# A change to a kernel

A Trainium2 kernel in raw Bass. Each change is traced through the code before it is run; then its result is given, and at the end why.

## The inputs

From the reference program:

~~~python
D_MODEL = 1024
BATCH = 1
SEQ = 512
DEPTH = 1
CHUNK = 64
GMLP_BLOCK = 128
GMLP_GROUPS = 4
GMLP_WIDTH = D_MODEL
GMLP_GROUP_DIM = GMLP_WIDTH // GMLP_GROUPS
SB_HEADS = 16
SB_HEAD_DIM = 64
SB_WIDTH = SB_HEADS * SB_HEAD_DIM
SB_QBLOCK = 128
D_FF = 2816
N_BRANCHES = 2
D_IN = 2 * GMLP_WIDTH + 3 * SB_WIDTH + N_BRANCHES * D_MODEL
EPS = 1e-6
HEAD_DIM = 64
N_SWA_HEADS = 8
N_SWA_KV = 2
WINDOW = 128
BLOCK = 128
N_DSA_HEADS = 4
N_IDX_HEADS = 4
IDX_DIM = 64
TOPK_MAX = 256
N_MEM_HEADS = 4
MEM_LEN = 256
N_BRANCH = 3
D_FF_2 = 4 * D_MODEL
ROPE_THETA = 10000.0
SWA_WIDTH = N_SWA_HEADS * HEAD_DIM
SWA_KV_WIDTH = N_SWA_KV * HEAD_DIM
DSA_WIDTH = N_DSA_HEADS * HEAD_DIM
MEM_WIDTH = N_MEM_HEADS * HEAD_DIM
IN_SPLITS = (SWA_WIDTH, SWA_KV_WIDTH, SWA_KV_WIDTH,
             DSA_WIDTH, HEAD_DIM, HEAD_DIM,
             N_IDX_HEADS * IDX_DIM, IDX_DIM, N_IDX_HEADS,
             MEM_WIDTH, N_BRANCH * D_MODEL)
D_IN_2 = sum(IN_SPLITS)
_drawn_inputs = setup_inputs
def setup_inputs(seed=0):
    out = dict(first_inputs(seed))
    for name, value in second_inputs(seed + 1).items():
        if name != "x":
            out[name + "_2"] = value
    return out
def setup_inputs(seed=0):
    import zlib
    import numpy as np
    out = dict(_drawn_inputs(seed))
    spreads = {}
    factors = {'b_gate': 4.069,
     'gmlp_ln_g': 3.45,
     'gmlp_ln_b': 3.111,
     'g_mix_2': 4.772,
     'b_gate_2': 28.043,
     'sinks_2': 64.0,
     'g_mem_2': 8.0,
     'g_mlp_2': 8.763,
     'g_final_2': 8.246}
    for name, (base, spread) in spreads.items():
        noise = np.random.default_rng([zlib.crc32(name.encode()), seed]).standard_normal(out[name].shape)
        drawn = base * np.exp(spread * noise) if base else spread * noise
        out[name] = __import__('jax').numpy.asarray(drawn.astype(out[name].dtype))
    for name, factor in factors.items():
        out[name] = (out[name] * factor).astype(out[name].dtype)
    return out
~~~

## The kernel

This version passes the check below. Parts that the changes do not touch are left out, as marked.

~~~python
from contextlib import ExitStack
import concourse.bass as bass
from concourse import mybir
from concourse.alu_op_type import AluOpType as ALU
ACT = mybir.ActivationFunctionType
AX = mybir.AxisListType
F32 = mybir.dt.float32
FR = mybir.dt.float32r
I32 = mybir.dt.int32
P = 128
BANK = 512
HD = 64
EPS = 1e-6
SCALE = HD ** -0.5
MASKED = -1e30
OUT_OF_REACH = -1e37
TAKEN = -3e38
ROUND = 1.5 * 2.0 ** 23
TWO_PI = (6.28125, 1.9350051879882812e-03, 3.0199159819567e-07)
PI = 3.1415925
CREDIT = ("pv_done", "wT_copied", "o_copied")
class Tally:
    def __init__(self):
        self.steps, self.i, self.per = dict.fromkeys(CREDIT, 1), None, {}
    def now(self, key, add=0):
        per = self.per.get(key, 0)
        return self.i * per + (self.steps.get(key, 0) + add) if per else self.steps.get(key, 0) + add
    def next(self, key, by=1):
        assert self.i is None or key in self.per, key
        self.steps[key] = self.steps.get(key, 0) + by
        return self.now(key)
    def unit(self):
        u = self.next("unit") - 1
        c, per = self.steps["unit"] - 1, self.per.get("unit", 0)
        assert per % 2 == 0
        landed = self.i * (16 * per) + 32 * (c // 2 + 1) if per else 32 * (c // 2 + 1)
        return u, c % 2, landed
    def loop(self, eng, turns, **per):
        return _Loop(self, eng, turns, per)
class _Loop:
    def __init__(self, tally, eng, turns, per):
        self.t, self.turns, self.per = tally, turns, per
        self.ctx = eng.Fori(0, turns)
    def __enter__(self):
        self.t.i, self.t.per = self.ctx.__enter__(), self.per
        self.before = dict(self.t.steps)
        return self.t.i
    def __exit__(self, *a):
        t = self.t
        if a[0] is None:
            made = {k: n - self.before.get(k, 0) for k, n in t.steps.items()}
            assert {k: n for k, n in made.items() if n} == self.per, (made, self.per)
            for k, n in self.per.items():
                t.steps[k] = self.before.get(k, 0) + n * self.turns
        t.i, t.per = None, {}
        return self.ctx.__exit__(*a)
def build(nc, A, out):
    D, S = A["x"].shape[2], A["x"].shape[1]
    KT, TT = D // P, S // P
    M_LEN = A["mem_2"].shape[1]
    PCOLS = 1732
    V_S, K_D, V_D, Q_I, K_I, W_I, Q_M = 640, 1024, 1088, 1152, 1408, 1472, 1476
    KDUP = PCOLS
    TILE_COLS = [0, 128, 256, 384, 768, 896, Q_I, Q_I + 128, Q_M, Q_M + 128] + [KDUP + P * j for j in range(4)]
    QS, QD, QI, QM, KS, KD, KI = 0, 4, 6, 8, 10, 12, 13
    ROWS = [("ff1_norm", 8), ("mix_norm", 8), ("ff2_norm", 8), ("g_mix_2", 8), ("g_mem_2", 8),
            ("g_mlp_2", 8), ("b_gate", 16), ("b_gate_2", 24)]
    COL = {name: sum(r for _, r in ROWS[:j]) for j, (name, _) in enumerate(ROWS)}
    NCOLS = sum(r for _, r in ROWS)
    HALVES_FF2, HALVES_MLP = 70, 138
    OB = [P * b * (b + 1) // 2 for b in range(TT)]
    ctx = ExitStack()
    with ctx:
        def sb(name, shape, dt=F32):
            return ctx.enter_context(nc.sbuf_tensor(name, shape, dt))
        def sem(name):
            return ctx.enter_context(nc.semaphore(name))
        x = sb("resid", [P, TT, D])
        h_hi = sb("h_hi", [P, KT, S], FR)
        h_lo = sb("h_lo", [P, KT, S], FR)
# ... lines 81 to 83 left out
        tmp = sb("tmp", [P, 2, 2, BANK])
# ... lines 85 to 88 left out
        before, after = wsT[:, 0, :], wsT[:, 1, :]
# ... lines 90 to 93 left out
        SS, VAR, REC, ROOT, NEW, R = (stat[:, 4 * j:4 * j + 4] for j in range(6))
# ... lines 95 to 99 left out
        def layout(gap, *tensors):
            with ExitStack() as c:
                if gap:
                    c.enter_context(nc.sbuf_tensor("gap_" + tensors[0][0], [P, gap], F32))
                return [c.enter_context(nc.sbuf_tensor(n, s, d)) for n, s, d in tensors]
        T16 = KT * S
        hid_hi, hid_lo, rows, mem_tok = layout(
            0, ("hid_hi", [P, 16, S], FR), ("hid_lo", [P, 16, S], FR), ("rows", [P, D], F32),
            ("mem_tok", [P, 2, D], F32))
# ... lines 109 to 133 left out
        ps = ctx.enter_context(nc.psum_tensor("ps", [P, 8, BANK], F32))
        x_in = sem("x_in")
        const_in = sem("const_in")
        rows_in = sem("rows_in")
# ... lines 138 to 142 left out
        half_freed = sem("half_freed")
        prod_ready = sem("prod_ready")
        acthi_ready = sem("acthi_ready")
        operand_ready = sem("operand_ready")
# ... lines 147 to 155 left out
        out_ready = sem("out_ready")
# ... lines 157 to 187 left out
        def kpn(name):
            return A[name][0].rearrange("(k p) n -> p k n", p=P)
        JOBS, CHOICE = [], []
# ... lines 191 to 198 left out
        EARLY = [0, 0, 1, 1, 1, 1, 0] + [0, 1, 1, 1, 1, 1, 0] + [0, 1, 1, 1, 0, 1, 1] + [1, 0, 1, 1, 1]
        LATE = [0, 0, 1, 1, 1, 1, 1] + [0, 0, 1, 1, 1, 1, 2] + [0, 0, 1, 0, 2, 1, 1] + [1, 2, 1, 1, 1]
        DONE = [8 + sum(EARLY[:j]) + sum(LATE[:j]) for j in range(len(JOBS) + 1)]
        GROUPS_BETWEEN = 6
        assert DONE[-1] == 8 * GROUPS_BETWEEN and all(8 * g in DONE for g in range(1, GROUPS_BETWEEN))
        def heads_of(kind, c):
            if kind in ("chosen", "index"):
                return [(2 * c + e, BANK * e) for e in range(2)]
            return [(4 * c + g, BANK * (g % 2) + 256 * (g // 2)) for g in range(4)]
        block = ctx.enter_context(nc.Block())
        @block.sync
        def _(sp):
            n = Tally()
            def unit(parts):
                u, slot, _ = n.unit()
                if n.i is not None or u >= 2:
                    sp.wait_ge(lo_ready, u - 1)
                for dst, src in parts(raw[:, slot]):
                    sp.dma_start(dst, src).then_inc(raw_ready[slot], 16)
            def slabs(w, k0, m, c0, width=BANK):
                a = (m + 1) // 2
                unit(lambda r: [(r[:, 0:a, 0:width], w[:, k0:k0 + a, bass.ds(c0, width)]),
                                (r[:, a:m, 0:width], w[:, k0 + a:k0 + m, bass.ds(c0, width)])])
            def gate_up(name, c0):
                gate, up = kpn(name + "_w_gate"), kpn(name + "_w_up")
                for k0 in (0, 4):
                    unit(lambda r: [(r[:, :, 0:256], gate[:, k0:k0 + 4, bass.ds(c0, 256)]),
                                    (r[:, :, 256:512], up[:, k0:k0 + 4, bass.ds(c0, 256)])])
            def groups(name, turns, c0, width=BANK, k0=0, kt=KT):
                w = kpn(name)
                with n.loop(sp, turns, unit=kt // 4) as i:
                    for k in range(k0, k0 + kt, 4):
                        slabs(w, k, 4, i * width + c0, width)
            def ffn(name, first):
                down = kpn(name + "_w_down")
                if first:
                    gate_up(name, 0)
                with n.loop(sp, 8 - first, unit=2) as i:
                    gate_up(name, i * 256 + 256 * first)
                groups(name + "_w_down", 2, 0, kt=16)
                with n.loop(sp, 3, unit=2) as i:
                    gate_up(name, i * 256 + 2048)
                with n.loop(sp, 2, unit=2) as i:
                    for k0 in (16, 19):
                        slabs(down, k0, 3, i * BANK)
# ... lines 244 to 269 left out
            for t in range(TT):
                sp.wait_ge(out_ready, TT + t + 1)
                sp.dma_start(out[0, t * P:(t + 1) * P, :], x[:, t, :]).then_inc(stored, 16)
            sp.wait_ge(stored, 16 * TT)
        @block.gpsimd
        def _(pool):
# ... lines 276 to 296 left out
            n.next("half_freed", 30 + 28)
            pool.wait_ge(half_freed, n.now("half_freed"))
            pool.memset(before, 1.0).then_inc(made, 1)
            pool.memset(after, 0.0).then_inc(made, 1)
# ... lines 301 to 306 left out
            def stage_qk(to, tile):
                pool.tensor_copy(to[:, 0, :], qT[:, tile(1), :]).then_inc(pair_ready, 1)
                pool.tensor_copy(to[:, 1, :], kT[:, tile(1), :]).then_inc(pair_ready, 1)
            def stage_v(to, tile):
                pool.wait_ge(pv_done, n.now("pv_done"))
                pool.tensor_copy(to[:, 2, :].rearrange("p (t c) -> p t c", t=TT),
                                 v_tok[:, :, tile(P)]).then_inc(v_ready, 1)
            def diagonals(hh):
                for b in range(TT):
                    pool.wait_ge(sig_ready, n.next("sig_ready"))
                    w = beta[:, hh, OB[b] + P * b:OB[b] + P * b + P]
                    pool.tensor_tensor(w, w, before, ALU.mult).then_inc(masked_ready, 1)
# ... lines 319 to 336 left out
            pool.wait_ge(half_freed, HALVES_FF2)
            pool.dma_start(rows[:], A["final_norm"].partition_broadcast(P)).then_inc(rows_in, 16)
            pool.dma_start(mem_tok[:], A["mem_2"][0].rearrange("(t p) d -> p t d", p=P)).then_inc(rows_in, 16)
            pool.dma_start(freq, A["inv_freq"].partition_broadcast(P)).then_inc(rows_in, 16)
            pool.memset(swa_mask, 0.0).then_inc(masks_made, 1)
            pool.wait_ge(masks_made, 1)
# ... lines 343 to 357 left out
            pool.wait_ge(half_freed, HALVES_MLP)
            pool.dma_start(rows[:], A["g_final_2"].partition_broadcast(P)).then_inc(rows_in, 16)
        @block.tensor
        def _(pe):
            n = Tally()
            def three(out_, w, a, weights_first, first, last):
                (wh, wl), (ah, al) = w, a
                for j, (p, q) in enumerate(((wh, ah), (wh, al), (wl, ah))):
                    lhs, rhs = (p, q) if weights_first else (q, p)
                    mm = pe.matmul(out_, lhs, rhs, start=first and j == 0, stop=last and j == 2)
                return mm
            def group(act, units, weights_first, width=BANK, first_group=False, operands=()):
                k, kt = 0, sum(units)
                for j, m in enumerate(units):
# ... lines 372 to 375 left out
                    for s in range(m):
                        for b in range(4):
                            if k == 0 and b in (0, 2) and not first_group:
                                pe.wait_ge(half_freed, n.now("half_freed", -1 if b == 0 else 0))
                            wc = slice(b * P, (b + 1) * P) if weights_first else slice(0, width)
                            ac = slice(0, S) if weights_first else slice(b * P, (b + 1) * P)
# ... lines 382 to 389 left out
                n.next("half_freed", 2)
            def groups(turns, act, units, weights_first, width=BANK, new=()):
                operands = fresh(*new)
                with n.loop(pe, turns, unit=len(units), half_freed=2):
                    group(act, units, weights_first, width, operands=operands)
            def fresh(*new):
                before = n.now("operand_ready")
                if new:
                    n.next("operand_ready", new[-1])
                return [before + k for k in new]
            def norm_transposes(tiles):
                for t in range(tiles):
                    pe.wait_ge(xn_ready, n.next("xn_ready"))
                    for k in range(KT):
                        tr = pe.transpose(ps[:, k, t * P:(t + 1) * P],
                                          tmp[:, t % 2, k // 4, (k % 4) * P:(k % 4 + 1) * P], ident[:])
                    tr.then_inc(xn_used, 1)
            h = (h_hi, h_lo)
            hid = (hid_hi, hid_lo)
            def ffn(first):
                norm_transposes(TT)
                if first:
                    group(h, (4, 4), True, first_group=True, operands=fresh(4, 8))
                    groups(7, h, (4, 4), True)
                else:
                    groups(8, h, (4, 4), True, new=(4, 8))
                groups(2, hid, (4, 4, 4, 4), False, new=(2, 4, 6, 8))
                groups(3, h, (4, 4), True)
                groups(2, hid, (3, 3), False, new=(2, 3))
            pe.wait_ge(made, 3)
            pe.wait_ge(const_in, 16 * (len(ROWS) + 9))
            pe.transpose(ps[:, 4, 0:NCOLS], col_rows[0:NCOLS, :], ident[0:NCOLS, 0:NCOLS]).then_inc(pv_done, 1)
            for g in range(4):
                tr = pe.transpose(ps[:, 5, g * P:(g + 1) * P], ws_raw[:, g, :], ident[:])
            tr.then_inc(cols_tr, 1)
            pe.wait_ge(cols_ready, 2)
            ffn(True)
            norm_transposes(TT)
# ... lines 428 to 442 left out
            groups(2, (ya_hi, ya_lo), (4, 4), True, new=(2, 4))
            pe.wait_ge(half_freed, n.now("half_freed"))
            def logits1(c, hh, first=False):
                if hh == 0:
                    pe.wait_ge(pair_ready, n.next("pair_ready", 2))
                half = slice(HD * hh, HD * hh + HD)
                for b in range(TT):
                    if not first:
                        pe.wait_ge(sig_ready, n.next("sig_ready"))
                    pe.matmul(ps[:, 4 + b, 0:P * (b + 1)], pairs[c][half, 0, b * P:(b + 1) * P],
                              pairs[c][half, 1, 0:P * (b + 1)], start=True, stop=True).then_inc(z_ready, 1)
            def transposes1(hh):
                pe.wait_ge(wT_copied, n.now("wT_copied"))
                n.next("wT_copied")
                for b in range(TT):
                    pe.wait_ge(w_ready, n.next("w_ready"))
                    for s in range(b + 1):
                        bank, col = ((0, b), (1, b - 1), (2, b - 2), (2, 2))[s]
                        tr = pe.transpose(ps[:, bank, col * P:(col + 1) * P],
                                          beta[:, hh, OB[b] + s * P:OB[b] + (s + 1) * P], ident[:])
                tr.then_inc(wT_ready, 1)
            def values1(c, hh, behind):
                pe.wait_ge(wT_copied, n.now("wT_copied", -behind))
                if hh == 0:
                    pe.wait_ge(v_ready, n.next("v_ready"))
                    pe.wait_ge(o_copied, n.now("o_copied"))
                    n.next("o_copied")
                for s, at in enumerate((0, 512, 896, 1152)):
                    mm = pe.matmul(ps[HD * hh:HD * hh + HD, 3, s * P:S],
                                   pairs[c][:, 2, s * P + HD * hh:s * P + HD * hh + HD],
                                   wT[:, at:at + S - s * P], start=s == 0, stop=s == TT - 1,
                                   skip_group_check=True)
                mm.then_inc(pv_done, 1)
# ... lines 476 to 486 left out
                    logits1(*heads4[g + 1])
                transposes1(g % 2)
                values1(*heads4[g - 1], 1)
            values1(*heads4[3], 0)
            pe.wait_ge(o_copied, n.now("o_copied"))
            groups(2, h, (4, 4), True)
            groups(2, h, (4, 4), True, new=(1, 2))
            groups(2, (m_hi, m_lo), (4, 4), False, new=(2, 4))
            ffn(False)
            norm_transposes(M_LEN // P)
            operands = fresh(4, 8)
            for j in range(2):
                u, slot, _ = n.unit()
                pe.wait_ge(lo_ready, u + 1)
                pe.wait_ge(operand_ready, operands[j])
                for s in range(4):
                    k = 4 * j + s
                    for b in range(4):
                        if k == 0 and b in (0, 2):
                            pe.wait_ge(half_freed, n.now("half_freed", -1 if b == 0 else 0))
                        keys = b < 2
                        wc = slice(b * P, (b + 1) * P) if keys else slice(256, 512)
                        ac = slice(0, M_LEN) if keys else slice((b - 2) * P, (b - 1) * P)
                        mm = three(ps[:, b, 0:256], (w_hi[:, slot, s, wc], w_lo[:, slot, s, wc]),
                                   (h_hi[:, k, ac], h_lo[:, k, ac]), keys, k == 0, k == KT - 1)
                        if k == KT - 1 and b in (1, 3):
                            mm.then_inc(half_ready, 1)
                if j == 0:
                    mm.then_inc(weights_used, 1)
            n.next("half_freed", 2)
            norm_transposes(TT)
            groups(2, h, (4, 4), False, new=(4, 8))
            groups(2, h, (4, 4), False, 354)
            def scores(j):
                kind, b, c, nk = JOBS[j]
                if j:
                    pe.wait_ge(z_freed, j)
                for g, at in heads_of(kind, c):
                    half = slice(HD * (g % 2), HD * (g % 2) + HD)
                    q0 = {"window": QS, "chosen": QD, "index": QI, "memory": QM}[kind] + g // 2
# ... lines 527 to 535 left out
            def transposes(j):
                kind, b, c, nk = JOBS[j]
                pe.wait_ge(prob_ready, n.next("prob_ready"))
                pe.wait_ge(o_copied, n.now("o_copied"))
                heads = heads_of(kind, c)
                for g, at in heads:
                    for kb in range(nk // P):
                        to = kb * len(heads) * P + (g % len(heads)) * P
                        tr = pe.transpose(ps[:, 6 + to // BANK, to % BANK:to % BANK + P],
                                          logits[:, at + kb * P:at + (kb + 1) * P], ident[:])
                tr.then_inc(pT_ready, 1)
            def values(j):
                kind, b, c, nk = JOBS[j]
# ... lines 549 to 563 left out
            def slab(at):
# ... lines 565 to 569 left out
                for b in range(4):
                    if k == 0 and b in (0, 2):
                        pe.wait_ge(half_freed, n.now("half_freed", -1 if b == 0 else 0))
                    mm = three(ps[:, b, :], (w_hi[:, slot, k % 4, b * P:(b + 1) * P], w_lo[:, slot, k % 4, b * P:(b + 1) * P]),
                               (h_hi[:, k, :], h_lo[:, k, :]), True, k == 0, k == KT - 1)
# ... lines 575 to 584 left out
            for j, c in enumerate(TILE_COLS):
                if j >= 4:
                    pe.wait_ge(tr_copied, j - 3)
                for t in range(TT):
                    tr = pe.transpose(ps[:, 4 + j % 4, t * P:(t + 1) * P], proj[:, t, c:c + P], ident[:])
                tr.then_inc(tr_ready, 1)
            pe.wait_ge(tr_copied, len(TILE_COLS))
            scores(0)
# ... lines 593 to 606 left out
                group((o_hi[:, 6:8, :], o_lo[:, 6:8, :]), (2,), True)
            groups(2, (m2_hi, m2_lo), (4, 4), False, new=(2, 4))
            norm_transposes(TT)
            for c in range(2):
                groups(4, h, (4, 4), True, new=() if c else (4, 8))
                groups(2, hid, (4, 4, 4, 4), False, new=(2, 4, 6, 8))
        @block.scalar
        def _(act):
            n = Tally()
            def split(units):
                for j in range(units):
                    _, slot, landed = n.unit()
                    if j:
                        act.wait_ge(weights_used, n.next("weights_used"))
                    elif n.i is not None or n.now("half_ready"):
                        act.wait_ge(half_ready, n.now("half_ready"))
                    act.wait_ge(raw_ready[slot], landed)
                    act.activation(w_hi[:, slot], raw[:, slot], ACT.Copy).then_inc(hi_ready, 1)
            def complete():
                act.wait_ge(half_ready, n.next("half_ready"))
            def passed(halves=2):
                n.next("half_ready", halves)
                n.next("half_freed", halves)
            def dve_groups(turns, units):
                with n.loop(act, turns, unit=units, weights_used=units - 1, half_ready=2, half_freed=2):
                    split(units)
                    passed()
            def copy_groups(turns, dst):
                with n.loop(act, turns, unit=2, weights_used=1, half_ready=2, half_freed=2) as i:
                    split(2)
                    for hf in range(2):
                        complete()
                        to = dst(i, hf)
                        act.activation(to, ps[:, 2 * hf:2 * hf + 2, 0:to.shape[2]], ACT.Copy).then_inc(half_freed, 1)
                        n.next("half_freed")
            def high(dst, src):
                act.wait_ge(prod_ready, n.next("prod_ready"))
                act.activation(dst, src, ACT.Copy).then_inc(acthi_ready, 1)
            def root():
                act.wait_ge(var_ready, n.next("var_ready"))
                act.activation(ROOT, REC, ACT.Sqrt).then_inc(root_ready, 1)
            def squares(src):
                act.activation(stat[:, 96:97], ident[:, 0:1], ACT.Sqrt)
                if n.now("half_freed"):
                    act.wait_ge(half_freed, n.now("half_freed", -1))
                for t in range(2):
                    act.activation(ps[:, 4 + 2 * t:6 + 2 * t, :],
                                   src[:, t, :].rearrange("p (a b) -> p a b", a=2), ACT.Square,
                                   accum_out=SS[:, t:t + 1]).then_inc(sq_ready, 1)
                root()
            def norm(src, tiles, gain):
                squares(src)
                act.wait_ge(xn_used, n.next("xn_used", tiles))
                for k in range(KT):
                    act.activation(h_hi[:, k, 0:tiles * P], ps[:, k, 0:tiles * P], ACT.Copy,
                                   scale=cols[:, gain + k:gain + k + 1]).then_inc(acthi_ready, 1)
            def gate_groups(turns, dst, bias, tile0=0):
                with n.loop(act, turns, unit=2, weights_used=1, half_ready=2, half_freed=2) as i:
                    split(2)
                    for b in range(4):
                        if b % 2 == 0:
                            complete()
                        a = act.activation(dst[:, bass.ds(i * 4 + (b + tile0), 1), :], ps[:, b:b + 1, :], ACT.Sigmoid,
                                           bias=cols[:, bass.ds(i * 4 + (b + bias), 1)])
                        if b % 2:
                            a.then_inc(half_freed, 1)
                            n.next("half_freed")
            def gate_up(i, tile0):
                split(2)
                complete()
                act.activation(tmp[:, 0], ps[:, 0:2, :], ACT.Silu).then_inc(half_freed, 1)
                n.next("half_ready")
                act.wait_ge(half_freed, n.next("half_freed", 2))
                act.activation(hid_hi[:, bass.ds(i * 2 + tile0, 2), :], tmp[:, 1], ACT.Copy).then_inc(acthi_ready, 1)
            def gates_up(turns, tile0):
                with n.loop(act, turns, unit=2, weights_used=1, half_ready=2, half_freed=2) as i:
                    gate_up(i, tile0)
            def ffn(gain, first=0):
                norm(x, TT, gain)
                if first:
                    gate_up(0, 0)
                gates_up(8 - first, 2 * first)
                dve_groups(2, 4)
                gates_up(3, 0)
                dve_groups(2, 2)
            act.wait_ge(raw_ready[0], n.unit()[2])
            act.activation(w_hi[:, 0], raw[:, 0], ACT.Copy).then_inc(hi_ready, 1)
            act.wait_ge(x_in, 16 * TT)
            act.wait_ge(cols_ready, 2)
            ffn(COL["ff1_norm"], 1)
            norm(x, TT, COL["mix_norm"])
            with n.loop(act, 2, unit=2, weights_used=1, half_ready=2, half_freed=2) as i:
                split(2)
                for t in range(TT):
# ... lines 701 to 707 left out
            for dst in (qT, kT):
                with n.loop(act, 2, unit=2, weights_used=1, half_ready=2, half_freed=2, var_ready=1) as i:
                    split(2)
                    root()
                    for hf in range(2):
                        complete()
                        act.activation(dst[:, bass.ds(i * 4 + 2 * hf, 2), :], ps[:, 2 * hf:2 * hf + 2, :],
                                       ACT.Copy).then_inc(half_freed, 1)
                        n.next("half_freed")
            copy_groups(2, lambda i, hf: v_tok[:, 2 * hf:2 * hf + 2, bass.ds(i * BANK, BANK)])
            for j in range(KT):
                act.wait_ge(mix_ready, j + 1)
                act.activation(vg[:, j].rearrange("p n t -> p (n t)"), ps[:, 4 + j % 4, :], ACT.Copy).then_inc(mix_copied, 1)
            with n.loop(act, 2, unit=2, weights_used=1, half_ready=2, half_freed=2, prod_ready=2) as i:
                split(2)
                for hf in range(2):
                    complete()
                    act.activation(tmp[:, 0], ps[:, 2 * hf:2 * hf + 2, :], ACT.Gelu).then_inc(half_freed, 1)
                    n.next("half_freed")
                    high(ya_hi[:, bass.ds(i * 4 + 2 * hf, 2), :], tmp[:, 1])
# ... lines 728 to 730 left out
            def sigmoids(hh):
                for b in range(TT):
                    nk = P * (b + 1)
                    act.wait_ge(z_ready, n.next("z_ready"))
                    act.activation(beta[:, hh, OB[b]:OB[b] + nk], ps[:, 4 + b, 0:nk], ACT.Sigmoid, scale=SCALE)
                    act.activation(keep[:, hh, OB[b] + b:OB[b] + b + nk], ps[:, 4 + b, 0:nk], ACT.Sigmoid,
                                   scale=-SCALE).then_inc(sig_ready, 1)
            def weights_out():
                act.wait_ge(wT_ready, n.next("wT_ready"))
                act.wait_ge(pv_done, n.now("pv_done"))
                n.next("pv_done")
                act.activation(wT[:, 0:512], ps[:, 0, :], ACT.Copy)
                act.activation(wT[:, 512:1280].rearrange("p (a b) -> p a b", a=2), ps[:, 1:3, 0:384],
                               ACT.Copy).then_inc(wT_copied, 1)
            sigmoids(0)
            with n.loop(act, KT - 1, z_ready=8, wT_ready=2, pv_done=2):
# ... lines 747 to 754 left out
            for j in range(2):
                act.activation(h_hi[:, 4 * j:4 * j + 4, :], qT[:, 4 * j:4 * j + 4, :], ACT.Copy).then_inc(acthi_ready, 1)
            with n.loop(act, 2, unit=2, weights_used=1, half_ready=2, half_freed=2, prod_ready=2) as i:
                split(2)
                for hf in range(2):
                    passed(1)
                    high(m_hi[:, bass.ds(i * 4 + 2 * hf, 2), :], merged[:, bass.ds(i * 4 + 2 * hf, 2), :])
            dve_groups(2, 2)
            ffn(COL["ff2_norm"])
            squares(x)
            act.wait_ge(rows_in, 48)
            act.wait_ge(out_ready, TT)
            norm(mem_tok, M_LEN // P, COL["g_mem_2"])
            split(2)
            complete()
            act.activation(memT[:], ps[:, 0:2, 0:256], ACT.Copy).then_inc(half_freed, 1)
            complete()
            act.activation(memv[:], ps[:, 2:4, 0:256], ACT.Copy).then_inc(half_freed, 1)
            n.next("half_freed", 2)
            norm(x, TT, COL["g_mix_2"])
            copy_groups(2, lambda i, hf: proj[:, 2 * hf:2 * hf + 2, bass.ds(i * BANK, BANK)])
            copy_groups(2, lambda i, hf: proj[:, 2 * hf:2 * hf + 2, bass.ds(i * 354 + 1024, 354)])
            between = [0, 0]
            def stream(done):
                while between[0] < 2 * GROUPS_BETWEEN and 4 * between[0] <= done:
                    if between[0] and between[0] % 2 == 0:
                        gates_out(between[1])
                        between[1] += 1
                    between[0] += 1
# ... lines 784 to 786 left out
                    else:
                        act.wait_ge(half_ready, n.now("half_ready"))
                    act.wait_ge(raw_ready[slot], landed)
                    act.activation(w_hi[:, slot], raw[:, slot], ACT.Copy).then_inc(hi_ready, 1)
            def gates_out(i):
                for b in range(4):
                    if b % 2 == 0:
                        complete()
                    c = COL["b_gate_2"] + 4 * i + b
                    a = act.activation(gates2[:, 4 * i + b, :], ps[:, b, :], ACT.Sigmoid, bias=cols[:, c:c + 1])
                    if b % 2:
                        a.then_inc(half_freed, 1)
                        n.next("half_freed")
# ... lines 800 to 804 left out
            for j in range(len(TILE_COLS)):
                act.wait_ge(tr_ready, j + 1)
                act.activation(qkT[:, j, :], ps[:, 4 + j % 4, :], ACT.Copy).then_inc(tr_copied, 1)
            z0 = n.now("z_ready")
            for j, (kind, b, c, nk) in enumerate(JOBS):
# ... lines 810 to 829 left out
                act.activation(pT[:, 0:w], ps[:, 6:8, :].rearrange("p a b -> p (a b)")[:, 0:w],
                               ACT.Copy).then_inc(pT_copied, 1)
            gates_out(GROUPS_BETWEEN - 1)
            act.wait_ge(o_copied, 1 + KT + 20)
            for j in range(2):
                act.activation(o_hi[:, 4 * j:4 * j + 4, :], oT[:, 4 * j:4 * j + 4, :], ACT.Copy).then_inc(acthi_ready, 1)
            for c in range(2):
                for kind in range(3):
# ... lines 838 to 845 left out
            for c in range(2):
                with n.loop(act, 4, unit=2, weights_used=1, half_ready=2, half_freed=2, prod_ready=2) as i:
                    split(2)
                    for hf in range(2):
                        complete()
                        act.activation(tmp[:, 0], ps[:, 2 * hf:2 * hf + 2, :], ACT.Relu).then_inc(half_freed, 1)
                        n.next("half_freed")
                        high(hid_hi[:, bass.ds(i * 4 + 2 * hf, 2), :], tmp[:, 1])
# ... lines 854 to 862 left out
        def _(dve):
            n = Tally()
            def step(ins):
                ins.then_inc(dve_step, 1)
                dve.wait_ge(dve_step, n.next("dve_step"))
            def split(units):
                for _ in range(units):
                    _, slot, _ = n.unit()
                    dve.wait_ge(hi_ready, n.next("hi_ready"))
                    dve.tensor_tensor(w_lo[:, slot], raw[:, slot], w_hi[:, slot].bitcast(F32),
                                      ALU.subtract).then_inc(lo_ready, 1)
            def complete():
                dve.wait_ge(half_ready, n.next("half_ready"))
            def freed(ins):
                ins.then_inc(half_freed, 1)
                n.next("half_freed")
            def low(dst, src, hi):
                dve.wait_ge(acthi_ready, n.next("acthi_ready"))
                dve.tensor_tensor(dst, src, hi.bitcast(F32), ALU.subtract).then_inc(operand_ready, 1)
                n.next("operand_ready")
            def act_groups(turns):
                with n.loop(dve, turns, unit=2, hi_ready=2, half_ready=2, half_freed=2):
                    split(2)
                    n.next("half_ready", 2)
                    n.next("half_freed", 2)
            def rsqrt(w, src, scale):
                V, C, Q, N_, O = (a[:, 0:w] for a in (VAR, REC, ROOT, NEW, R))
                step(dve.tensor_scalar(V, src, scale, EPS, ALU.mult, ALU.add))
                dve.reciprocal(C, V).then_inc(var_ready, 1)
                dve.wait_ge(root_ready, n.next("root_ready"))
                step(dve.tensor_tensor(N_, Q, Q, ALU.mult))
                step(dve.tensor_tensor(N_, N_, V, ALU.mult))
                step(dve.tensor_scalar(N_, N_, -0.5, 1.5, ALU.mult, ALU.add))
                step(dve.tensor_tensor(O, Q, N_, ALU.mult))
            def squares(src, tiles):
                if tiles > 2 and n.now("half_freed"):
                    dve.wait_ge(half_freed, n.now("half_freed"))
                for t in range(2, tiles):
                    ins = dve.tensor_tensor_reduce(ps[:, 2 * t - 4:2 * t - 2, :].rearrange("p a b -> p (a b)"),
                                                   src[:, t, :], src[:, t, :], 1.0, 0.0, ALU.mult, ALU.add,
                                                   SS[:, t:t + 1])
                if tiles > 2:
                    step(ins)
                dve.wait_ge(sq_ready, n.next("sq_ready", 2))
                rsqrt(4, SS, 1.0 / D)
            def norm(src, tiles, gain):
                squares(src, tiles)
                for t in range(tiles):
                    if t >= 2:
                        dve.wait_ge(xn_used, n.now("xn_used", t - 1))
                    dve.tensor_scalar(tmp[:, t % 2].rearrange("p a b -> p (a b)"), src[:, t, :], R[:, t:t + 1],
                                      None, ALU.mult).then_inc(xn_ready, 1)
                n.next("xn_used", tiles)
                for k in range(KT):
                    dve.wait_ge(acthi_ready, n.next("acthi_ready"))
                    dve.scalar_tensor_tensor(out=h_lo[:, k, 0:tiles * P], in0=ps[:, k, 0:tiles * P],
                                             scalar=cols[:, gain + k:gain + k + 1],
                                             in1=h_hi[:, k, 0:tiles * P].bitcast(F32), op0=ALU.mult,
                                             op1=ALU.subtract).then_inc(operand_ready, 1)
                    n.next("operand_ready")
            def last_norm(rows_at):
                squares(x, TT)
                dve.wait_ge(rows_in, rows_at)
                for t in range(TT):
                    dve.scalar_tensor_tensor(out=x[:, t, :], in0=x[:, t, :], scalar=R[:, t:t + 1], in1=rows[:],
                                             op0=ALU.mult, op1=ALU.mult).then_inc(out_ready, 1)
            def gate_up(turns):
                with n.loop(dve, turns, unit=2, hi_ready=2, half_ready=2, half_freed=2, acthi_ready=1, operand_ready=1) as i:
                    split(2)
                    dve.wait_ge(half_freed, n.next("half_freed"))
                    n.next("half_ready")
                    complete()
                    freed(dve.tensor_tensor(tmp[:, 1], tmp[:, 0], ps[:, 2:4, :], ALU.mult))
                    low(hid_lo[:, bass.ds(i * 2, 2), :], tmp[:, 1], hid_hi[:, bass.ds(i * 2, 2), :])
            def residual(turns, units, scale):
                with n.loop(dve, turns, unit=units, hi_ready=units, half_ready=2, half_freed=2) as i:
                    split(units)
                    add(i, scale)
            def add(i, scale):
                for hf in range(2):
                    complete()
                    to = x[:, 2 * hf:2 * hf + 2, bass.ds(i * BANK, BANK)]
                    freed(dve.scalar_tensor_tensor(out=to, in0=ps[:, 2 * hf:2 * hf + 2, :], scalar=scale, in1=to,
                                                   op0=ALU.mult, op1=ALU.add))
            def ffn(gain):
                norm(x, TT, gain)
                gate_up(8)
                residual(2, 4, 0.5)
                gate_up(3)
                residual(2, 2, 0.5)
            dve.wait_ge(cols_tr, 1)
            dve.tensor_copy(cols[:], ps[:, 4, 0:NCOLS]).then_inc(cols_ready, 1)
            wsrc = ps[:, 5, :].rearrange("p (g t) -> p g t", g=4)
            dve.tensor_copy(wsT[0:64], wsrc[0:64]).then_inc(wT_copied, 1)
            dve.memset(wsT[64:128, :, 0:64], 0.0).then_inc(o_copied, 1)
            dve.tensor_copy(wsT[64:128, :, 64:128], wsrc[64:128, :, 64:128]).then_inc(cols_ready, 1)
            split(1)
            dve.wait_ge(x_in, 16 * TT)
            ffn(COL["ff1_norm"])
# ... lines 962 to 987 left out
            with n.loop(dve, 2, unit=2, hi_ready=2, half_ready=2, half_freed=2, acthi_ready=2, operand_ready=2) as i:
                split(2)
                for hf in range(2):
# ... lines 991 to 993 left out
                    dve.wait_ge(half_freed, n.next("half_freed"))
                    dve.wait_ge(operand_ready, n.now("operand_ready"))
                    dve.tensor_tensor(tmp[:, 1], tmp[:, 0], merged[:, t, :], ALU.mult).then_inc(prod_ready, 1)
                    low(ya_lo[:, t, :], tmp[:, 1], ya_hi[:, t, :])
            act_groups(2)
# ... lines 999 to 1009 left out
            def scans(hh):
                for b in range(TT):
                    nk, at = P * (b + 1), OB[b] + b
                    dve.wait_ge(sig_ready, n.next("sig_ready"))
                    k = keep[:, hh, at + P * b:at + nk]
                    step(dve.tensor_tensor(k, k, after, ALU.max))
                    k = keep[:, hh, at:at + nk][:, ::-1]
                    step(dve.tensor_tensor_scan(k, k, k, 1.0, ALU.mult, ALU.bypass))
                    w = beta[:, hh, OB[b]:OB[b] + nk]
                    dve.wait_ge(masked_ready, n.next("masked_ready"))
                    dve.tensor_tensor(w, w, keep[:, hh, at + 1:at + 1 + nk], ALU.mult).then_inc(w_ready, 1)
            def pair_out(tile):
                dve.wait_ge(pv_done, n.next("pv_done", 2))
                dve.tensor_copy(qT[:, tile, :], ps[:, 3:4, :]).then_inc(o_copied, 1)
# ... lines 1024 to 1035 left out
            with n.loop(dve, 2, unit=2, hi_ready=2, half_ready=2, half_freed=2, acthi_ready=2, operand_ready=2) as i:
                split(2)
                for hf in range(2):
                    t = bass.ds(i * 4 + 2 * hf, 2)
                    complete()
                    dve.tensor_tensor(tmp[:, 0], gate_b[:, t, :], ps[:, 2 * hf:2 * hf + 2, :],
                                      ALU.mult).then_inc(half_freed, 1)
                    dve.wait_ge(half_freed, n.next("half_freed"))
                    dve.tensor_tensor(merged[:, t, :], merged[:, t, :], tmp[:, 0], ALU.add).then_inc(prod_ready, 1)
                    low(m_lo[:, t, :], merged[:, t, :], m_hi[:, t, :])
            residual(2, 2, 1.0)
            ffn(COL["ff2_norm"])
            last_norm(48)
            norm(mem_tok, M_LEN // P, COL["g_mem_2"])
            split(2)
            n.next("half_ready", 2)
            n.next("half_freed", 2)
            norm(x, TT, COL["g_mix_2"])
            step(dve.tensor_copy(pos_f, pos_i[:]))
            for t in range(TT):
                ins = dve.tensor_scalar(ang[:, 32 * t:32 * t + 32], freq, pos_f[:, t:t + 1], None, ALU.mult)
            step(ins)
            step(dve.tensor_scalar(turns, ang, 1.0 / (2 * 3.141592653589793), ROUND, ALU.mult, ALU.add))
            step(dve.tensor_scalar(turns, turns, -ROUND, None, ALU.add))
            for part in TWO_PI:
                step(dve.scalar_tensor_tensor(out=ang, in0=turns, scalar=-part, in1=ang, op0=ALU.mult, op1=ALU.add))
            dve.tensor_scalar(r_sin, ang, PI, -PI, ALU.min, ALU.max)
# ... lines 1063 to 1067 left out
            between = [0]
            def stream(done):
                while between[0] < 2 * GROUPS_BETWEEN and 4 * between[0] <= done:
                    between[0] += 1
                    split(1)
            stream(0)
            dve.wait_ge(sin_ready, 1)
            dve.wait_ge(half_freed, n.now("half_freed"))
            for c0, heads in ((0, 10), (768, 5), (Q_I, 5)):
                both = proj[:, :, c0:c0 + HD * heads].rearrange("p t (h w) -> p t h w", w=HD)
# ... lines 1078 to 1094 left out
            dve.tensor_copy(vals[:, :, 2 * HD:3 * HD], proj[:, :, V_D:V_D + HD])
            dve.tensor_scalar(w_idx, proj[:, :, W_I:W_I + 4], 1.0 / 16, None, ALU.mult).then_inc(rope_ready, 1)
            z0 = 8 * KT
            def outputs(j):
                kind, b, c, nk = JOBS[j]
                dve.wait_ge(o_ready, n.next("o_ready"))
                tiles = 1 if kind == "chosen" else 2
                t0 = {"window": 2 * c, "chosen": 4 + c, "memory": 6}[kind]
                src = ps[0:HD, 6, 0:2 * P * tiles].rearrange("p (a e t) -> p a e t", a=tiles, e=2)
                for e in range(2):
                    ins = dve.tensor_copy(oT[HD * e:HD * e + HD, t0:t0 + tiles, b * P:(b + 1) * P], src[:, :, e, :])
                ins.then_inc(o_copied, 1)
            def choose(b, rounds, last):
                if not rounds:
                    return
                dve.wait_ge(causal_ready, b + 1)
                sc = flat[:, 0:P * (b + 1)]
                for r in range(rounds):
                    step(dve.max(mx8, sc))
                    step(dve.match_replace(sc, mx8, sc, TAKEN))
                if last:
                    dve.tensor_scalar(mask[:, 0:P * (b + 1)], sc, 10 * OUT_OF_REACH, MASKED,
                                      ALU.is_gt, ALU.mult).then_inc(choice_made, 1)
                    dve.wait_ge(choice_made, b)
            unread = None
            for j, (kind, b, c, nk) in enumerate(JOBS):
                if kind == "index":
# ... lines 1122 to 1127 left out
                    for g in range(1, 4):
                        ins = dve.scalar_tensor_tensor(out=sc, in0=flat[:, g * BANK:g * BANK + nk],
                                                       scalar=w_idx[:, b, g:g + 1], in1=sc, op0=ALU.mult, op1=ALU.add)
                        if g < 3:
                            step(ins)
                    ins.then_inc(iscore_ready, 1)
                    if unread is not None:
                        outputs(unread)
# ... lines 1136 to 1140 left out
                dve.wait_ge(z_ready, z0 + j + 1)
                dve.wait_ge(pT_ready, n.now("pT_ready"))
                n.next("pT_ready")
                if kind == "memory":
# ... lines 1145 to 1217 left out
_INS = ["x", "ff1_norm", "ff1_w_gate", "ff1_w_up", "ff1_w_down", "mix_norm", "w_in", "b_gate",
# ... lines 1219 to 1222 left out
def kernel(**inputs):
# ... lines 1224 to 1228 left out
    def give(name, a):
        arrays[f"in_{name}"] = a
        aps[name] = nc.dram_tensor(f"in_{name}", a.shape, mybir.dt.from_np(a.dtype), kind="ExternalInput").ap()
# ... lines 1232 to 1236 left out
    out = nc.dram_tensor("out_0", shape, F32, kind="ExternalOutput").ap()
# ... lines 1238 to 1241 left out
~~~

## The check

Each version is built for the chip and then run in the instruction-level simulator with its race detector on. The run must end, and the outputs must be finite and agree with the reference within bounds. A version can fail by a data race, a semaphore race, a deadlock, NaN or inf, wrong values, a read of memory that it has not written, or a refusal by the build. The simulator fills memory that was never written with NaN and refuses most reads of bytes that still belong to an earlier tile.

## Change 1, to the kernel above

~~~diff
--- before.py
+++ after.py
@@ -205,6 +205,8 @@
             if kind in ("chosen", "index"):
                 return [(2 * c + e, BANK * e) for e in range(2)]
             return [(4 * c + g, BANK * (g % 2) + 256 * (g // 2)) for g in range(4)]
+        def normed(tiles, k):
+            return ps[:, k, :] if tiles == TT else ps[:, 4 + k // 2, (k % 2) * M_LEN:(k % 2 + 1) * M_LEN]
         block = ctx.enter_context(nc.Block())
         @block.sync
         def _(sp):
@@ -401,7 +403,7 @@
                 for t in range(tiles):
                     pe.wait_ge(xn_ready, n.next("xn_ready"))
                     for k in range(KT):
-                        tr = pe.transpose(ps[:, k, t * P:(t + 1) * P],
+                        tr = pe.transpose(normed(tiles, k)[:, t * P:(t + 1) * P],
                                           tmp[:, t % 2, k // 4, (k % 4) * P:(k % 4 + 1) * P], ident[:])
                     tr.then_inc(xn_used, 1)
             h = (h_hi, h_lo)
@@ -415,6 +417,8 @@
                     groups(8, h, (4, 4), True, new=(4, 8))
                 groups(2, hid, (4, 4, 4, 4), False, new=(2, 4, 6, 8))
                 groups(3, h, (4, 4), True)
+                if not first:
+                    norm_transposes(M_LEN // P)
                 groups(2, hid, (3, 3), False, new=(2, 3))
             pe.wait_ge(made, 3)
             pe.wait_ge(const_in, 16 * (len(ROWS) + 9))
@@ -493,7 +497,6 @@
             groups(2, h, (4, 4), True, new=(1, 2))
             groups(2, (m_hi, m_lo), (4, 4), False, new=(2, 4))
             ffn(False)
-            norm_transposes(M_LEN // P)
             operands = fresh(4, 8)
             for j in range(2):
                 u, slot, _ = n.unit()
@@ -514,6 +517,7 @@
                 if j == 0:
                     mm.then_inc(weights_used, 1)
             n.next("half_freed", 2)
+            pe.wait_ge(half_freed, n.now("half_freed"))
             norm_transposes(TT)
             groups(2, h, (4, 4), False, new=(4, 8))
             groups(2, h, (4, 4), False, 354)
@@ -613,8 +617,8 @@
         @block.scalar
         def _(act):
             n = Tally()
-            def split(units):
-                for j in range(units):
+            def split(units, done=0):
+                for j in range(done, units):
                     _, slot, landed = n.unit()
                     if j:
                         act.wait_ge(weights_used, n.next("weights_used"))
@@ -656,9 +660,11 @@
                 root()
             def norm(src, tiles, gain):
                 squares(src)
+                normed_high(tiles, gain)
+            def normed_high(tiles, gain):
                 act.wait_ge(xn_used, n.next("xn_used", tiles))
                 for k in range(KT):
-                    act.activation(h_hi[:, k, 0:tiles * P], ps[:, k, 0:tiles * P], ACT.Copy,
+                    act.activation(h_hi[:, k, 0:tiles * P], normed(tiles, k)[:, 0:tiles * P], ACT.Copy,
                                    scale=cols[:, gain + k:gain + k + 1]).then_inc(acthi_ready, 1)
             def gate_groups(turns, dst, bias, tile0=0):
                 with n.loop(act, turns, unit=2, weights_used=1, half_ready=2, half_freed=2) as i:
@@ -688,6 +694,9 @@
                 gates_up(8 - first, 2 * first)
                 dve_groups(2, 4)
                 gates_up(3, 0)
+                if not first:
+                    act.wait_ge(rows_in, 48)
+                    norm(mem_tok, M_LEN // P, COL["g_mem_2"])
                 dve_groups(2, 2)
             act.wait_ge(raw_ready[0], n.unit()[2])
             act.activation(w_hi[:, 0], raw[:, 0], ACT.Copy).then_inc(hi_ready, 1)
@@ -761,17 +770,17 @@
                     high(m_hi[:, bass.ds(i * 4 + 2 * hf, 2), :], merged[:, bass.ds(i * 4 + 2 * hf, 2), :])
             dve_groups(2, 2)
             ffn(COL["ff2_norm"])
+            split(1)
             squares(x)
-            act.wait_ge(rows_in, 48)
+            split(2, 1)
             act.wait_ge(out_ready, TT)
-            norm(mem_tok, M_LEN // P, COL["g_mem_2"])
-            split(2)
+            squares(x)
             complete()
             act.activation(memT[:], ps[:, 0:2, 0:256], ACT.Copy).then_inc(half_freed, 1)
             complete()
             act.activation(memv[:], ps[:, 2:4, 0:256], ACT.Copy).then_inc(half_freed, 1)
             n.next("half_freed", 2)
-            norm(x, TT, COL["g_mix_2"])
+            normed_high(TT, COL["g_mix_2"])
             copy_groups(2, lambda i, hf: proj[:, 2 * hf:2 * hf + 2, bass.ds(i * BANK, BANK)])
             copy_groups(2, lambda i, hf: proj[:, 2 * hf:2 * hf + 2, bass.ds(i * 354 + 1024, 354)])
             between = [0, 0]
@@ -894,19 +903,20 @@
                 step(dve.tensor_tensor(N_, N_, V, ALU.mult))
                 step(dve.tensor_scalar(N_, N_, -0.5, 1.5, ALU.mult, ALU.add))
                 step(dve.tensor_tensor(O, Q, N_, ALU.mult))
-            def squares(src, tiles):
+            def squares(src, tiles, spare=None):
+                spare = ps[:, 0:4, :].rearrange("p (a b) c -> p a (b c)", a=2) if spare is None else spare
                 if tiles > 2 and n.now("half_freed"):
                     dve.wait_ge(half_freed, n.now("half_freed"))
                 for t in range(2, tiles):
-                    ins = dve.tensor_tensor_reduce(ps[:, 2 * t - 4:2 * t - 2, :].rearrange("p a b -> p (a b)"),
+                    ins = dve.tensor_tensor_reduce(spare[:, t - 2, :],
                                                    src[:, t, :], src[:, t, :], 1.0, 0.0, ALU.mult, ALU.add,
                                                    SS[:, t:t + 1])
                 if tiles > 2:
                     step(ins)
                 dve.wait_ge(sq_ready, n.next("sq_ready", 2))
                 rsqrt(4, SS, 1.0 / D)
-            def norm(src, tiles, gain):
-                squares(src, tiles)
+            def norm(src, tiles, gain, spare=None):
+                squares(src, tiles, spare)
                 for t in range(tiles):
                     if t >= 2:
                         dve.wait_ge(xn_used, n.now("xn_used", t - 1))
@@ -915,13 +925,13 @@
                 n.next("xn_used", tiles)
                 for k in range(KT):
                     dve.wait_ge(acthi_ready, n.next("acthi_ready"))
-                    dve.scalar_tensor_tensor(out=h_lo[:, k, 0:tiles * P], in0=ps[:, k, 0:tiles * P],
+                    dve.scalar_tensor_tensor(out=h_lo[:, k, 0:tiles * P], in0=normed(tiles, k)[:, 0:tiles * P],
                                              scalar=cols[:, gain + k:gain + k + 1],
                                              in1=h_hi[:, k, 0:tiles * P].bitcast(F32), op0=ALU.mult,
                                              op1=ALU.subtract).then_inc(operand_ready, 1)
                     n.next("operand_ready")
-            def last_norm(rows_at):
-                squares(x, TT)
+            def last_norm(rows_at, spare=None):
+                squares(x, TT, spare)
                 dve.wait_ge(rows_in, rows_at)
                 for t in range(TT):
                     dve.scalar_tensor_tensor(out=x[:, t, :], in0=x[:, t, :], scalar=R[:, t:t + 1], in1=rows[:],
@@ -949,6 +959,8 @@
                 gate_up(8)
                 residual(2, 4, 0.5)
                 gate_up(3)
+                if gain == COL["ff2_norm"]:
+                    norm(mem_tok, M_LEN // P, COL["g_mem_2"])
                 residual(2, 2, 0.5)
             dve.wait_ge(cols_tr, 1)
             dve.tensor_copy(cols[:], ps[:, 4, 0:NCOLS]).then_inc(cols_ready, 1)
@@ -1045,12 +1057,13 @@
                     low(m_lo[:, t, :], merged[:, t, :], m_hi[:, t, :])
             residual(2, 2, 1.0)
             ffn(COL["ff2_norm"])
-            last_norm(48)
-            norm(mem_tok, M_LEN // P, COL["g_mem_2"])
-            split(2)
+            spare = tmp[:, :, :, :].rearrange("p a b c -> p a (b c)")
+            split(1)
+            last_norm(48, spare)
+            split(1)
+            norm(x, TT, COL["g_mix_2"], spare)
             n.next("half_ready", 2)
             n.next("half_freed", 2)
-            norm(x, TT, COL["g_mix_2"])
             step(dve.tensor_copy(pos_f, pos_i[:]))
             for t in range(TT):
                 ins = dve.tensor_scalar(ang[:, 32 * t:32 * t + 32], freq, pos_f[:, t:t + 1], None, ALU.mult)
~~~

### Trace

1. The hunks, in order.
- `normed(tiles, k)` is new: bank k for four tiles, or 256 columns of bank 4 + k//2 for two.
- PE `norm_transposes` writes through it.
- PE `ffn(False)` transposes the memory after `groups(3, h, ...)`; the later call is removed.
- PE gains `wait_ge(half_freed, n.now("half_freed"))` before `norm_transposes(TT)`.
- ACT `split(units, done=0)` can be cut in two; `norm` is cut into `squares` and `normed_high`.
- ACT `ffn` gains `wait_ge(rows_in, 48)` and `norm(mem_tok, ...)`; the tail becomes split(1), squares, split(2, 1), wait `out_ready`, squares, evacuation, `normed_high`.
- DVE `squares`, `norm` and `last_norm` gain `spare`, which is `tmp` at the tail instead of banks 0-3. The memory norm moves into `ffn`; the tail is split(1), `last_norm`, split(1), `norm(x)`.

2. Shapes of `normed`. M_LEN = 256 gives k = 0: bank 4, columns 0-255; k = 1: bank 4, 256-511; k = 7: bank 7, 256-511. Tiles t = 0, 1 take 128 columns each, so all eight fit. The default spare is [P, 2, 1024] over banks 0-3, the same bytes as before. The `tmp` spare is also [P, 2, 1024]. VectorE writing fp32 to SBUF is legal.

3. Does the memory norm overwrite `h_hi` while PE still reads it? ACT waits `xn_used`, which the transposes raise after `groups(3, h, ...)`. The Trainium skill's TensorE page says matmuls complete in program order. The following `groups(2, hid, (3, 3), ...)` reads `hid`. No overlap in `h`.

4. Is `mem_tok` landed? Pool loads it after `half_freed` >= 70. The first FFN has 8+2+3+2 = 15 groups, 30 halves; the mixer has 14 input groups and 2+2+2 output groups, 40 halves; so 70 is the start of the second FFN. ACT waits `rows_in` 48 before its squares. DVE has no wait of its own, but reads `mem_tok` only after `sq_ready`, which ACT raises after that wait.

5. `tmp` and PSUM in the moved norm. ACT's last read of `tmp[:, 1]` raises `acthi_ready`, which DVE's `low` awaits before `norm` starts. ACT squares into banks 4-7; DVE awaits `sq_ready`, then raises `xn_ready`, then PE writes banks 4-7. The (3, 3) groups use banks 0-3 while ACT and DVE read 4-7. PE's first of those groups needs no new bank. This place is ordered.

6. Could `operand_ready` counts slip? With `before` = v at the (3, 3) groups, DVE increments are gate-ups v+1..v+3, then the norm's v+4..v+11. PE waits v+2 and v+3, and later `fresh(4, 8)` starts from v+3 and waits v+7 and v+11. That matches the DVE order.

7. Unit streaming. ACT converted unit 0 before the first FFN, so every `split(2)` makes unit 1 of its own group and unit 0 of the next. At the tail, `split(1)` makes the memory group's unit 1 after `half_ready`; `split(2, 1)` waits `weights_used` and makes unit 0 of the next group. PE raises `weights_used` after the memory group's unit 0, which needs only an earlier `lo_ready`, operands v+7 and freed halves. DVE splits unit 1 before `last_norm`, so PE's unit 1 can run. No cycle appears.

8. The second circle: ACT `root()` waits `var_ready` from DVE's `norm(x)`; DVE reaches it after its second `split(1)`, fed by ACT's `split(2, 1)`, which precedes `wait_ge(out_ready, TT)`. DVE then writes tiles 0 and 1 of `tmp` and waits `xn_used`. PE's new wait needs the memory halves freed, which ACT does after `root()`. The chain runs forward, and that PE wait also keeps the transposes off banks 0-3 until `memT` and `memv` are out.

9. `tmp` as spare in `last_norm`: the memory transposes that read it precede the residual groups on PE, and DVE waits the full `half_freed`. Scratch writes end with `step(ins)`. In `norm(x)` the scratch is again stepped before `tensor_scalar` fills `tmp`. Closed by `step(ins)`.

10. Now `x` on DVE at the tail. Writer, in `last_norm`: `dve.scalar_tensor_tensor(out=x[:, t, :], ...).then_inc(out_ready, 1)` for t = 0..3. Reader, in `norm(x, ..., spare)`: `tensor_tensor_reduce(spare[:, t - 2, :], src[:, t, :], src[:, t, :], ...)` for t = 2, 3. Which wait makes DVE see its writes complete?
- In the old order DVE awaited the memory norm's `sq_ready`. ACT raised those after `act.wait_ge(out_ready, TT)`, so the four writes were behind the wait. That memory norm is gone from between them.
- The new neighbours are `split(1)` with `wait_ge(hi_ready, ...)`, and inside `squares` `wait_ge(half_freed, n.now("half_freed"))`.
- The `hi_ready` increment comes from ACT's `split(2, 1)`, issued before `act.wait_ge(out_ready, TT)`. It carries no knowledge of these writes.
- DVE's `half_freed` tally still stands at the residual's last half, since `n.next("half_freed", 2)` now comes after the norm. `last_norm` already met that value, before the writes.
- `sq_ready` is awaited only after the two reduces.
So nothing orders the completion of the writes of x[:, 2] and x[:, 3] before the reads.

11. Does one queue suffice for that pair? The Trainium skill's VectorE page says the DRAIN does not make a same-engine read-after-write safe, and that a semaphore or one intervening DVE op removed the stale reads measured. Here one op, the `w_lo` subtraction, lies between write 3 and the reduce of tile 2. On silicon the values may therefore be right. The check, however, has a race detector that needs an ordering. The kernel's dependent DVE chains use `step`, and `squares` itself waits on `half_freed`, which for tiles 2 and 3 of `x` is DVE's own increment from `add`. That fits a detector that wants a completion wait within one engine.

12. Tiles 0 and 1 of `x`: ACT waits `out_ready` 4 before its second `squares(x)`, so its reads are ordered. DVE reads them in `tensor_scalar` only after `sq_ready`, which ACT raises after that wait. `SS[:, 0:2]` is rewritten by ACT after `out_ready`, behind DVE's stepped read. Only the two reduces are exposed.

13. Weighing: banks, counts, `mem_tok` and the unit stream all close. The one open pair is the write of x[:, 2:4] in `last_norm` against its read in the following `squares`, on every schedule, because no wait left between them covers these writes. The forecast is a data race reported there; the doubt left is whether the detector accepts queue order with an op between.

Verdict before the run: it fails with a data race (chance of passing: 17 in 100).

### Result

The version failed with a data race.

~~~text
PsumBankConflict: PSUM bank conflict (core 0): DVE READ(ps) and the earlier Activation READ(ps) both use PSUM bank 4, partitions 0-31, and nothing orders them: the earlier instruction is Activation instruction #413 and engine DVE is only synchronized with Activation instructions through #412.
Prior Instruction I-7516 : ACT Activation out=[dt.float32r@h_hi_set+512:[[4096, 128], [1, 256]]] in=[dt.float32@ps_set+2304:[[4096, 128], [1, 256]], 0, dt.float32@cols_set+33:[[88, 128], [1, 1]], 0] func=ActivationFunctionType.Copy  update:S[acthi_ready]++1
Current Instruction I-9155 : DVE TensorScalarPtr wait:S[acthi_ready]>=57 out=[dt.float32r@h_lo_set:[[4096, 128], [1, 256]]] in=[dt.float32@ps_set+2048:[[4096, 128], [1, 256]], dt.float32@cols_set+32:[[88, 128], [1, 1]], dt.float32@h_hi_set:[[4096, 128], [1, 256]]] op0=AluOpType.mult reverse0=False op1=AluOpType.subtract reverse1=False apply_transpose=False is_tensor_scalar_addr=False is_scalar_tensor_tensor=True is_tensor_tensor_scan=False negate_second_output=False  update:S[operand_ready]++1
~~~

## Trying a fix

The message sets DVE reading `ps_set+2048` (bank 4, columns 0-255, k = 0) against ACT instruction #413 reading `ps_set+2304` (k = 1, same bank); DVE is synchronized only through #412. The new `normed` puts two k in each of banks 4-7 for two tiles. ACT raises `acthi_ready` after k = 0 and moves to k = 1, while DVE starts k = 0 after `acthi_ready` >= 57. Step 5 missed this. The repair must hold DVE until ACT has read both halves of a bank: two increments awaited at each even k. This keeps the packing, which leaves banks 0-3 to the groups. The same lack of ordering, found in step 10, stands at the tail: `norm(x, TT, ...)` reads `x[:, 2:4]` after the writes of `last_norm`, so DVE needs `out_ready` at TT.

~~~diff
--- before.py
+++ after.py
@@ -925,5 +925,6 @@
                 n.next("xn_used", tiles)
                 for k in range(KT):
-                    dve.wait_ge(acthi_ready, n.next("acthi_ready"))
+                    if tiles == TT or k % 2 == 0:
+                        dve.wait_ge(acthi_ready, n.next("acthi_ready", 1 if tiles == TT else 2))
                     dve.scalar_tensor_tensor(out=h_lo[:, k, 0:tiles * P], in0=normed(tiles, k)[:, 0:tiles * P],
                                              scalar=cols[:, gain + k:gain + k + 1],
@@ -1062,4 +1063,5 @@
             last_norm(48, spare)
             split(1)
+            dve.wait_ge(out_ready, TT)
             norm(x, TT, COL["g_mix_2"], spare)
             n.next("half_ready", 2)
~~~

For two tiles DVE counts 2, 2, 2, 2, so the total of eight is kept; ACT is in bank 5 or later when DVE reads bank 4. ACT's eight copies wait on nothing from DVE's reads, so no cycle appears. The four `out_ready` increments are DVE's own and precede its wait, which orders the writes of `x`. The doubt left is a fault hidden at the tail or in left-out lines that relied on the old order. Chance of passing: 84 in 100.

The patched version passed the check.

The run confirms the patched version; it was not run on a chip. The waits of two cure the bank fault at its source: ACT has left a bank before DVE enters it. DVE gives up its overlap with ACT inside a pair of k; the packing stays. The `out_ready` wait orders the writes of `x[:, 2:4]` before the reduces, but no run tested that hunk alone.

## Why change 1 failed

The check counts two unordered accesses of different engines to one bank and partition group as a conflict, two reads at disjoint columns included. In the passing kernel `ps[:, k, 0:tiles * P]` gave each k its own bank, so a wait per k sufficed. The Trainium skill's PSUM page says ScalarE-read with VectorE-read on one bank × quadrant raises `PSUM_COLLISION`, and colliding readers mostly get wrong data, so a chip would be exposed too.

The trace in hindsight. The forecast of a data race was right, but not for the reported cause: the trace rested on step 10, while the message names the memory norm's reads.

Step 5, "This place is ordered", is false: a wait on `acthi_ready` for one k does not keep ACT's next read out of DVE's bank. Step 2 had written down both halves of bank 4 without testing the two readers. Step 13 is false in "banks, counts, `mem_tok` and the unit stream all close" and in "The one open pair".

The pair of step 10 stands in the failing version by its printed lines. The patched version adds `dve.wait_ge(out_ready, TT)` before that norm. Whether the check would report the pair alone was not run, and step 11's view of the detector is a guess.

To carry over. When a change packs two tiles that had separate PSUM banks into one bank, in the same 32-partition quadrants, check every pair of engines that walk the tiles one step apart: a wait per tile no longer separates them, even if both only read and their columns differ.
